# A change to a kernel

A Trainium2 kernel in Tile. Each change is traced through the code before it is run; then its result is given, and at the end why.

## The inputs

From the reference program:

~~~python
D_MODEL = 2048
BATCH = 1
SEQ = 256
DEPTH = 1
A_HEADS = 8
A_HEAD_DIM = 128
A_WIDTH = A_HEADS * A_HEAD_DIM
MOBA_BLOCK = 256
MOBA_TOPK = 3
MOBA_Q_CHUNK = 16
ROPE_THETA = 500000.0
ROPE_DIM = A_HEAD_DIM // 4
R_HEADS = 8
R_KEY_DIM = 128
R_VAL_DIM = 128
R_KWIDTH = R_HEADS * R_KEY_DIM
R_VWIDTH = R_HEADS * R_VAL_DIM
R_CHUNK = 64
N_BRANCH = 2
D_FF = 4 * D_MODEL
D_IN = 3 * A_WIDTH + 2 * R_KWIDTH + 2 * R_VWIDTH + N_BRANCH * D_MODEL
EPS = 1e-6
kernel_name = "hybrid_moba_hgrn2_gated_merge_block"
_drawn_inputs = setup_inputs
def setup_inputs(seed: int = 0) -> dict:
    key = jax.random.key(seed)
    ks = jax.random.split(key, 16)
    f32 = jnp.float32
    def nrm(k, shape, fan_in):
        return jax.random.normal(k, shape, f32) * (fan_in ** -0.5)
    def gain(k, shape):
        return 1.0 + 0.02 * jax.random.normal(k, shape, f32)
    return {
        "x": jax.random.normal(ks[0], (BATCH, SEQ, D_MODEL), f32),
        "w_in": nrm(ks[1], (DEPTH, D_MODEL, D_IN), D_MODEL),
        "b_gate": 0.02 * jax.random.normal(ks[2], (DEPTH, N_BRANCH, D_MODEL), f32),
        "attn_norm_g": gain(ks[3], (DEPTH, D_MODEL)),
        "q_norm_g": gain(ks[4], (DEPTH, A_HEAD_DIM)),
        "k_norm_g": gain(ks[5], (DEPTH, A_HEAD_DIM)),
        "hgrn_lb_logits": 0.5 * jax.random.normal(ks[6], (DEPTH + 1, R_KWIDTH), f32),
        "hgrn_out_norm_g": gain(ks[7], (DEPTH, R_VAL_DIM)),
        "w_up_a": nrm(ks[8], (DEPTH, A_WIDTH, D_MODEL), A_WIDTH),
        "w_up_r": nrm(ks[9], (DEPTH, R_VWIDTH, D_MODEL), R_VWIDTH),
        "w_out": nrm(ks[10], (DEPTH, D_MODEL, D_MODEL), D_MODEL),
        "mlp_norm_g": gain(ks[11], (DEPTH, D_MODEL)),
        "w_mlp1": nrm(ks[12], (DEPTH, D_MODEL, D_FF), D_MODEL),
        "w_mlp2": nrm(ks[13], (DEPTH, D_FF, D_MODEL), D_FF),
    }
def setup_inputs(seed=0):
    import zlib
    import numpy as np
    out = dict(_drawn_inputs(seed))
    spreads = {}
    factors = {'b_gate': 8.0,
     'attn_norm_g': 7.369,
     'q_norm_g': 8.0,
     'k_norm_g': 8.0,
     'hgrn_lb_logits': 2.976,
     'hgrn_out_norm_g': 31.956,
     'mlp_norm_g': 9.127}
    for name, (base, spread) in spreads.items():
        noise = np.random.default_rng([zlib.crc32(name.encode()), seed]).standard_normal(out[name].shape)
        drawn = base * np.exp(spread * noise) if base else spread * noise
        out[name] = jnp.asarray(drawn.astype(out[name].dtype))
    for name, factor in factors.items():
        out[name] = (out[name] * factor).astype(out[name].dtype)
    return out
~~~

## The kernel

This version passes the check below.

~~~python
from contextlib import ExitStack
import numpy as np
import concourse.bass as bass
import concourse.tile as tile
from concourse import mybir
from concourse._compat import with_exitstack
F32 = mybir.dt.float32
F32R = mybir.dt.float32r
I32 = mybir.dt.int32
AF = mybir.ActivationFunctionType
OP = mybir.AluOpType
AX = mybir.AxisListType
P = 128
T = 256
D = 2048
KD = D // P
NH = 8
FF = 8192
EPS = 1e-6
NEG = -1e30
UW = 2048
LEVELS = 8
WARM = 8
@with_exitstack
def layer_kernel(ctx: ExitStack, tc: tile.TileContext, xT, vecs, wv, wm, wg, wu, wo, w1, w2, cf, cm, out):
    nc = tc.nc
    cp = ctx.enter_context(tc.tile_pool(name="const", bufs=1))
    wp = ctx.enter_context(tc.tile_pool(name="weights", bufs=3))
    dp = ctx.enter_context(tc.tile_pool(name="spill", bufs=1, space=bass.MemoryType.DRAM))
    catp = ctx.enter_context(tc.tile_pool(name="cat", bufs=1))
    early = ExitStack()
    pool = {
        "g": early.enter_context(tc.tile_pool(name="gen", bufs=20)),
        "s": early.enter_context(tc.tile_pool(name="small", bufs=3)),
        "m": early.enter_context(tc.tile_pool(name="pmain", bufs=4, space=bass.MemoryType.PSUM)),
        "p": early.enter_context(tc.tile_pool(name="pside", bufs=4, space=bass.MemoryType.PSUM)),
    }
    cnt = [0]
    def uid(s):
        cnt[0] += 1
        return f"{s}_{cnt[0]}"
    def g4(s, shape=(P, 1024), dt=F32):
        return pool["g"].tile(list(shape), dt, tag="g", name=uid(s))
    def s1(s, dt=F32, n=256):
        return pool["s"].tile([P, n], dt, tag=f"s{n}", name=uid(s), bufs=6 if n == 256 else 3)
    def bank(s, where="p"):
        return pool[where].tile([P, 512], F32, tag="b", name=uid(s))
    units = []
    for u in range(16):
        units.append(wv[u])
    for u in range(40):
        units.append(wm[u])
    for u in range(16):
        units.append(wg[u])
    for u in range(16):
        units += [wm[40 + u], wu[u]]
    for u in range(16):
        units.append(wo[u])
    MLP = len(units)
    def rows(k, b):
        half, s, q = k // 8, k // 4 % 2, k % 4
        at = 32 * half + 8 * b
        w = w2[at : at + 8].rearrange("(u s) p f -> s p u f", s=2)[s]
        return w[:, :, q * 512 : (q + 1) * 512]
    split = {}
    raws = {}
    def pieces(u):
        n = 4 if u < 2 else 2 if u < 6 else 1
        w = UW // n
        return [slice(i * w, (i + 1) * w) for i in range(n)]
    def load(u):
        if u >= len(units) or u in raws:
            return
        raws[u] = wp.tile([P, UW], F32, tag="raw", name=f"raw{u}")
        for s in pieces(u):
            if u < 4:
                load_x(u, s)
            nc.sync.dma_start(raws[u][:, s], units[u][:, s])
    xr = []
    def load_x(c, s):
        if s.start == 0:
            xr.append(g4("xr", (P, 4, T)))
        if s.start % 1024 == 0:
            k = slice(s.start // 512, s.start // 512 + 2)
            nc.sync.dma_start(xr[c][:, k, :], xT[c][:, k, :])
    def two_parts(u):
        return [wp.tile([P, UW], F32R, tag=n, name=f"{n}{u}") for n in ("hi", "lo")]
    def cut(u):
        if u >= len(units):
            return
        raw = raws.pop(u)
        hi, lo = two_parts(u)
        for s in pieces(u):
            if u < 4:
                parts_of_x(range(4 * u + s.start // 512, 4 * u + s.stop // 512))
            nc.scalar.activation(hi[:, s], raw[:, s], AF.Copy)
            nc.vector.tensor_sub(lo[:, s], raw[:, s], hi[:, s].bitcast(F32))
        split[u] = (hi, lo)
    AHEAD = 2
    done = [0]
    later = []
    def ahead(u):
        if u < MLP:
            load(u)
            cut(u)
        elif u - MLP < len(later):
            split[u] = later[u - MLP][0]()
    def unit():
        u = done[0]
        done[0] += 1
        ahead(u + AHEAD)
        return split.pop(u)
    side = []
    budget = [0.0]
    def step(allow=2.8):
        budget[0] = min(allow, budget[0] + allow)
        for s in list(side[:2]):
            if budget[0] <= 0:
                break
            c = next(s, None)
            if c is None:
                side.remove(s)
            else:
                budget[0] -= c
    def drain():
        while side:
            for s in list(side):
                if next(s, None) is None:
                    side.remove(s)
    NV = 16 + 16 + 32 + 3 + 16
    vt = cp.tile([P, NV], F32, name="vt")
    nc.scalar.dma_start(vt, vecs)
    warm = pool["g"].tile([P, 512], F32R, tag="g", name="warm")
    nc.vector.memset(warm.bitcast(F32), 0.0)
    pwarm = bank("pwarm")
    for i in range(WARM):
        nc.tensor.matmul(pwarm, warm[:, :P], warm, start=True, stop=True)
    first = cp.tile([P, 1], F32, name="first")
    nc.scalar.activation(first, warm[:, :1].bitcast(F32), AF.Copy)
    for u in range(3):
        load(u)
    ident = cp.tile([P, P], F32, name="ident")
    ahead_consts = pool["s"].tile([P, 768], F32, name="consts", bufs=1)
    cmask = ahead_consts[:, :256]
    rope = ahead_consts[:32, 256:768]
    eye32 = cp.tile([P, 32], I32, name="eye32")
    left = cp.tile([P, 5, 16], I32, name="left")
    def load_consts():
        nc.sync.dma_start(ident, cf[:, :128])
        nc.sync.dma_start(cmask, cf[:, 128:384])
        nc.sync.dma_start(rope, cf[:32, 384:896])
        for b in range(4):
            r = slice(32 * b, 32 * b + 32)
            nc.sync.dma_start(eye32[r], cm[r, 32 * b : 32 * b + 32])
            m = cm[r, 128:].rearrange("p (v c) -> p v c", v=5)
            nc.sync.dma_start(left[r], m[:, :, 16 * b : 16 * b + 16])
    g_in = vt[:, 0:16]
    g_mlp = vt[:, 16:32]
    b_gate = vt[:, 32:64].rearrange("p (a k) -> p a k", a=2)
    g_q, g_k, g_o = (vt[:, 64 + i : 65 + i] for i in range(3))
    lbl = vt[:, 67:83].rearrange("p (a h) -> p a h", a=2)
    ones_r = cp.tile([P, P], F32R, name="ones_r")
    nc.vector.memset(ones_r.bitcast(F32), 1.0)
    ones = cp.tile([P, P], F32, name="ones")
    nc.vector.memset(ones, 1.0)
    eps_t = cp.tile([P, 1], F32, name="eps_t")
    nc.vector.memset(eps_t, EPS)
    lsc_t = cp.tile([P, 1], F32, name="lsc_t")
    nc.vector.memset(lsc_t, float(-0.5 * np.log(128.0)))
    xcat = catp.tile([P, KD, 512], F32R, tag="cat", name="xcat")
    def parts_of_x(ks):
        for k in ks:
            src = xr[k // 4][:, k % 4, :]
            nc.scalar.activation(xcat[:, k, :T], src, AF.Copy, scale=g_in[:, k : k + 1])
            nc.vector.scalar_tensor_tensor(
                xcat[:, k, T:], src, g_in[:, k : k + 1], xcat[:, k, :T].bitcast(F32), op0=OP.mult, op1=OP.subtract
            )
    for u in range(2):
        cut(u)
    def rms_rows(ps, dst, n):
        nc.scalar.activation(dst, ps, AF.Sqrt, scale=1.0 / n, bias=eps_t)
        nc.vector.reciprocal(dst, dst)
    rstd = cp.tile([P, T], F32, name="rstd")
    rcol = cp.tile([P, 2], F32, name="rcol")
    lb = cp.tile([P, 2, NH], F32, name="lb")
    def prepare():
        acc = g4("acc", (P, 4, T))
        for c in range(4):
            if c == 0:
                nc.scalar.activation(acc, xr[0], AF.Square)
            else:
                sq = g4("xsq", (P, 4, T))
                nc.scalar.activation(sq, xr[c], AF.Square)
                nc.vector.tensor_add(acc, acc, sq)
            if c % 2:
                yield 1.2 * c
        ssum = s1("ssum")
        nc.vector.tensor_reduce(ssum, acc.rearrange("p k t -> p t k"), axis=AX.X, op=OP.add)
        yield 1.2
        ps = bank("ps_ss")
        for t in range(2):
            nc.tensor.matmul(ps[:, t : t + 1], ssum[:, t * P : (t + 1) * P], ones[:, :1], start=True, stop=True)
        rms_rows(ps[:, :2], rcol, D)
        ps = bank("ps_ss")
        nc.tensor.matmul(ps[:, :T], ones, ssum, start=True, stop=True)
        rms_rows(ps[:, :T], rstd, D)
        yield 2.2
        lbm = cp.tile([P, NH], F32, name="lbm")
        lbe = cp.tile([P, 2, NH], F32, name="lbe")
        nc.vector.tensor_max(lbm, lbl[:, 0, :], lbl[:, 1, :])
        for i in range(2):
            nc.vector.tensor_sub(lbe[:, i, :], lbl[:, i, :], lbm)
        nc.scalar.activation(lbe, lbe, AF.Exp)
        nc.vector.tensor_add(lbm, lbe[:, 0, :], lbe[:, 1, :])
        nc.vector.reciprocal(lbm, lbm)
        nc.vector.tensor_mul(lb[:, 0, :], lbe[:, 0, :], lbm)
        nc.vector.tensor_scalar(lb[:, 1, :], lb[:, 0, :], -1.0, 1.0, op0=OP.mult, op1=OP.add)
        yield 1.0
    vv, ii = [[g4(n, (P, 1024)) for _ in range(2)] for n in ("v", "i")]
    def leave(c, pst):
        for t in range(2):
            dst = (vv if c < 2 else ii)[t][:, (c % 2) * 512 : (c % 2 + 1) * 512]
            nc.scalar.activation(dst, pst[t], AF.Copy, scale=rcol[:, t : t + 1])
    full = []
    for c in range(4):
        pst = [bank(f"pv{t}", "m") for t in range(2)]
        for q in range(4):
            hi, lo = unit()
            hi, lo = (x.rearrange("p (k f) -> p k f", k=4) for x in (hi, lo))
            for k in range(4):
                kk = 4 * q + k
                for t in range(2):
                    xh = xcat[:, kk, t * P : (t + 1) * P]
                    xl = xcat[:, kk, T + t * P : T + (t + 1) * P]
                    nc.tensor.matmul(pst[t], xh, hi[:, k, :], start=(kk == 0), stop=False)
                    nc.tensor.matmul(pst[t], xh, lo[:, k, :], start=False, stop=False)
                    nc.tensor.matmul(pst[t], xl, hi[:, k, :], start=False, stop=(kk == KD - 1))
            if c == 0 and q == 3:
                load_consts()
                side.append(prepare())
            step(3.6)
            if q == 3 and full:
                leave(*full.pop())
        full.append((c, pst))
    leave(*full.pop())
    def ws(parts, pst=None):
        pst = pst if pst is not None else bank("pw", "m")
        n = len(parts)
        for i, (h, l, cat) in enumerate(parts):
            nc.tensor.matmul(pst, h, cat, start=(i == 0), stop=False)
        for i, (h, l, cat) in enumerate(parts):
            nc.tensor.matmul(pst[:, T:], l, cat[:, :T], start=False, stop=(i == n - 1))
        return pst
    def unit_parts(hi, lo, cats, off=0):
        return [
            (hi[:, off + k * P : off + (k + 1) * P], lo[:, off + k * P : off + (k + 1) * P], c)
            for k, c in enumerate(cats)
        ]
    def summed(pst, dst):
        c = s1("cross")
        nc.scalar.activation(c, pst[:, T:], AF.Copy)
        nc.vector.tensor_add(dst, pst[:, :T], c)
    xcats = [xcat[:, k, :] for k in range(KD)]
    def project(dst):
        pst = ws(unit_parts(*unit(), xcats))
        s = s1("s")
        summed(pst, s)
        nc.vector.tensor_mul(dst, s, rstd)
    def to_parts(dst, src, lo_engine=None):
        nc.scalar.activation(dst[0], src, AF.Copy)
        nc.vector.tensor_sub(dst[1], src, dst[0].bitcast(F32))
    orc = [None] * NH
    oac = [None] * NH
    ro = [None] * 2
    def recur(g, q, f):
        sg = g4("rsg", (P, 4, T))
        nc.scalar.activation(sg, q, AF.Sigmoid)
        nc.scalar.activation(f, f, AF.Sigmoid)
        nc.vector.tensor_mul(q, q, sg)
        yield 1.2
        for h in range(4):
            hh = 4 * g + h
            nc.vector.tensor_scalar(
                f[:, h, :], f[:, h, :], lb[:, 1, hh : hh + 1], lb[:, 0, hh : hh + 1], op0=OP.mult, op1=OP.add
            )
        ks = g4("rks", (P, 4, T))
        nc.vector.tensor_scalar(ks, f, -1.0, 1.0, op0=OP.mult, op1=OP.add)
        sd = g4("rsd", (P, 8, P))
        nc.gpsimd.memset(sd, 0.0)
        near = s1("near").rearrange("p (i t) -> p i t", i=8)
        nc.gpsimd.memset(near, 0.0)
        yield 1.5
        pd = bank("pd")
        for h in range(4):
            for t in range(2):
                for b in range(4):
                    c = slice(t * P + 32 * b, t * P + 32 * b + 32)
                    i = 2 * h + t
                    nc.tensor.matmul(
                        pd[32 * b : 32 * b + 32, i * 32 : (i + 1) * 32], ks[:, h, c], q[:, h, c], start=True, stop=True
                    )
        nc.vector.copy_predicated(
            near,
            eye32[:, None, :].to_broadcast([P, 8, 32]),
            pd[:, :256].rearrange("p (i t) -> p i t", i=8),
        )
        qp = g4("rqp", (P, 4, T))
        nc.vector.tensor_mul(qp, q, f)
        yield 2.3
        sx = g4("rsx", (P, 4, P))
        tot = f.rearrange("p h t -> p (h t)")
        for lv in range(LEVELS):
            h2 = 1 << lv
            nb = P // (2 * h2)
            pd = bank("pd")
            if lv < 7:
                for h in range(4):
                    for t in range(2):
                        i = 2 * h + t
                        if lv < 5:
                            for b in range(4):
                                c = slice(t * P + 32 * b, t * P + 32 * b + 32)
                                rhs = qp[:, h, c].rearrange("p (n a j) -> p n a j", a=2, j=h2)[:, :, 1, :]
                                dst = pd[32 * b : 32 * b + 32, i * 16 : (i + 1) * 16]
                                nc.tensor.matmul(
                                    dst.rearrange("p (n j) -> p n j", j=h2), ks[:, h, c], rhs, start=True, stop=True
                                )
                            continue
                        for n in range(nb):
                            at = n * 2 * h2
                            c = t * P + at
                            nc.tensor.matmul(
                                pd[at : at + h2, i * h2 : (i + 1) * h2],
                                ks[:, h, c : c + h2], qp[:, h, c + h2 : c + 2 * h2], start=True, stop=True,
                            )
                if lv < 5:
                    mk = left[:, lv, :].rearrange("p (n j) -> p n j", j=h2)
                    dst = near.rearrange("p i (n a j) -> p i n a j", a=2, j=h2)[:, :, :, 1, :]
                    nc.vector.copy_predicated(
                        dst,
                        mk[:, None, :, :].to_broadcast([P, 8, 16 // h2, h2]),
                        pd[:, :128].rearrange("p (i n j) -> p i n j", i=8, j=h2),
                    )
                    if lv == 4:
                        for b in range(4):
                            r = slice(32 * b, 32 * b + 32)
                            nc.scalar.activation(sd[r, :, r], near[r], AF.Copy)
                else:
                    for n in range(nb):
                        at = n * 2 * h2
                        nc.scalar.activation(
                            sd[at : at + h2, :, at + h2 : at + 2 * h2],
                            pd[at : at + h2, : 8 * h2].rearrange("p (i j) -> p i j", i=8), AF.Copy,
                        )
                kv = ks.rearrange("p h (n a j) -> p (h n) a j", a=2, j=h2)
                qv = qp.rearrange("p h (n a j) -> p (h n) a j", a=2, j=h2)
                tv = tot.rearrange("p (n a) -> p n a", a=2)
                n = kv.shape[1]
                nc.vector.tensor_mul(kv[:, :, 0, :], kv[:, :, 0, :], tv[:, :, 1:2].to_broadcast([P, n, h2]))
                nc.vector.tensor_mul(qv[:, :, 1, :], qv[:, :, 1, :], tv[:, :, 0:1].to_broadcast([P, n, h2]))
                nt = pool["s"].tile([P, n], F32, tag="tot" if n > 256 else "tots", name=uid("tot"), bufs=2)
                nc.vector.tensor_mul(nt, tv[:, :, 0], tv[:, :, 1])
                tot = nt
                yield 2.2
            else:
                for h in range(4):
                    nc.tensor.matmul(
                        pd[:, h * P : (h + 1) * P], ks[:, h, :P], qp[:, h, P:], start=True, stop=True
                    )
                nc.scalar.activation(sx, pd.rearrange("p (h t) -> p h t", h=4), AF.Copy)
                yield 0.1
        o = g4("ro", (P, 4, T))
        for b in range(2):
            po = bank("po")
            for j in range(2):
                h = 2 * b + j
                hc = slice((4 * g + h) * P, (4 * g + h + 1) * P)
                nc.tensor.matmul(po[:, j * T : j * T + P], ii[0][:, hc], sd[:, 2 * h, :], start=True, stop=True)
                nc.tensor.matmul(po[:, j * T + P : (j + 1) * T], ii[0][:, hc], sx[:, h, :], start=True, stop=False)
                nc.tensor.matmul(
                    po[:, j * T + P : (j + 1) * T], ii[1][:, hc], sd[:, 2 * h + 1, :], start=False, stop=True
                )
            nc.scalar.activation(o[:, 2 * b : 2 * b + 2, :], po.rearrange("p (h t) -> p h t", h=2), AF.Copy)
        ro[g] = o
        yield 0.1
    def head_rms(x, log_scale=0.0):
        sq = g4("sq", (P, 4, T))
        nc.scalar.activation(sq, x, AF.Square)
        yield 0.1
        sh = g4("sqh", (P, 4, T), F32R)
        nc.scalar.activation(sh, sq, AF.Copy)
        sl = g4("sql", (P, 4, T), F32R)
        nc.vector.tensor_sub(sl, sq, sh.bitcast(F32))
        yield 1.2
        for b in range(2):
            pb = bank("pb")
            hs = slice(2 * b, 2 * b + 2)
            nc.tensor.matmul(pb, ones_r, sh[:, hs, :], start=True, stop=False)
            nc.tensor.matmul(pb, ones_r, sl[:, hs, :], start=False, stop=True)
            nc.scalar.activation(
                sq[:, hs, :], pb.rearrange("p (h t) -> p h t", h=2), AF.Ln, scale=1.0 / P, bias=eps_t
            )
        nc.scalar.activation(sq, sq, AF.Exp, scale=-0.5, bias=log_scale)
        yield 0.1
        return sq
    def recur_out(g, sg):
        o = ro[g]
        rs = yield from head_rms(o)
        nc.vector.scalar_tensor_tensor(o, o, g_o, rs, op0=OP.mult, op1=OP.mult)
        nc.vector.tensor_mul(o, o, sg)
        yield 2.3
        for b in range(2):
            oc = g4("orc", (P, 2, 512), F32R)
            to_parts((oc[:, :, :T], oc[:, :, T:]), o[:, 2 * b : 2 * b + 2, :])
            for j in range(2):
                orc[4 * g + 2 * b + j] = oc[:, j, :]
        yield 1.2
    shuf = [(i + 16) % 32 for i in range(32)]
    def rotate(x):
        r = pool["g"].tile([32, 4, T], F32, tag="g", name=uid("rot"))
        nc.vector.stream_shuffle(r, x[:32], shuf)
        nc.vector.tensor_mul(x[:32], x[:32], rope[:, None, :T].to_broadcast([32, 4, T]))
        yield 2.3
        nc.vector.tensor_mul(r, r, rope[:, None, T:].to_broadcast([32, 4, T]))
        nc.vector.tensor_add(x[:32], x[:32], r)
        yield 2.3
    def attend(g, q, k):
        rq = yield from head_rms(q, lsc_t)
        nc.vector.scalar_tensor_tensor(q, q, g_q, rq, op0=OP.mult, op1=OP.mult)
        yield 1.2
        yield from rotate(q)
        rk = yield from head_rms(k)
        nc.vector.scalar_tensor_tensor(k, k, g_k, rk, op0=OP.mult, op1=OP.mult)
        yield 1.2
        yield from rotate(k)
        nmx = pool["s"].tile([P, 8], F32, tag="c8", name=uid("nmx"), bufs=8)
        sm = pool["s"].tile([P, 8], F32, tag="c8", name=uid("sm"), bufs=8)
        pt = []
        l0 = g4("l0", (P, 4, P))
        l1 = g4("l1", (P, 4, T))
        for t, l in ((0, l0), (1, l1)):
            w = (t + 1) * P
            mk = cmask[:, T - w :]
            per = 512 // w
            for b in range(4 // per):
                pl = bank("pl")
                for j in range(per):
                    h = b * per + j
                    nc.tensor.matmul(
                        pl[:, j * w : (j + 1) * w], q[:, h, t * P : (t + 1) * P], k[:, h, :w], start=True, stop=True
                    )
                nc.vector.tensor_add(
                    l[:, b * per : (b + 1) * per, :],
                    pl.rearrange("p (h s) -> p h s", h=per),
                    mk[:, None, :].to_broadcast([P, per, w]),
                )
            c = slice(4 * t, 4 * t + 4)
            nc.vector.tensor_reduce(nmx[:, c], l, axis=AX.X, op=OP.max, negate=True)
            for h in range(4):
                i = 4 * t + h
                nc.scalar.activation(
                    l[:, h, :], l[:, h, :], AF.Exp, bias=nmx[:, i : i + 1], accum_out=sm[:, i : i + 1]
                )
            yield 1.5 * (t + 1)
            nc.vector.reciprocal(sm[:, c], sm[:, c])
            nc.vector.tensor_mul(l, l, sm[:, c][:, :, None].to_broadcast([P, 4, w]))
            yield 0.6 * (t + 1) + 0.2
            for s in range(t + 1):
                ptr = bank("ptr")
                for h in range(4):
                    nc.tensor.transpose(ptr[:, h * P : (h + 1) * P], l[:, h, s * P : (s + 1) * P], ident)
                d = g4("pt", (P, 4, P))
                nc.scalar.activation(d, ptr.rearrange("p (h t) -> p h t", h=4), AF.Copy)
                pt.append(d)
            yield 0.1
        for b in range(2):
            po = bank("po")
            for j in range(2):
                h = 2 * b + j
                hc = slice((4 * g + h) * P, (4 * g + h + 1) * P)
                nc.tensor.matmul(po[:, j * T : j * T + P], vv[0][:, hc], pt[0][:, h, :], start=True, stop=True)
                nc.tensor.matmul(po[:, j * T + P : (j + 1) * T], vv[0][:, hc], pt[1][:, h, :], start=True, stop=False)
                nc.tensor.matmul(po[:, j * T + P : (j + 1) * T], vv[1][:, hc], pt[2][:, h, :], start=False, stop=True)
            oc = g4("oac", (P, 2, 512), F32R)
            to_parts((oc[:, :, :T], oc[:, :, T:]), po.rearrange("p (h t) -> p h t", h=2))
            for j in range(2):
                oac[4 * g + 2 * b + j] = oc[:, j, :]
        yield 1.2
    for g in range(2):
        q = g4("rq", (P, 4, T))
        f = g4("rf", (P, 4, T))
        for d in (q, f):
            for h in range(4):
                project(d[:, h, :])
                step()
        side.append(recur(g, q, f))
    for g in range(2):
        sg = g4("sgr", (P, 4, T))
        for h in range(4):
            project(sg[:, h, :])
            step()
        nc.scalar.activation(sg, sg, AF.Sigmoid)
        side.append(recur_out(g, sg))
    for g in range(2):
        q = g4("aq", (P, 4, T))
        k = g4("ak", (P, 4, T))
        for d in (q, k):
            for h in range(4):
                project(d[:, h, :])
                step()
        side.append(attend(g, q, k))
    ga = []
    for j in range(KD):
        if j % 4 == 0:
            gt = g4("ga", (P, 4, T))
        project(gt[:, j % 4, :])
        ga.append(gt[:, j % 4, :])
        step()
    drain()
    mcat = []
    for j in range(KD):
        gr = s1("gr")
        project(gr)
        sig = nc.scalar.activation(gr, gr, AF.Sigmoid, bias=b_gate[:, 1, j : j + 1])
        with tc.issue_after(sig.ins):
            nc.scalar.activation(ga[j], ga[j], AF.Sigmoid, bias=b_gate[:, 0, j : j + 1])
        hi, lo = unit()
        pr = ws(unit_parts(hi, lo, orc, 1024))
        pa = ws(unit_parts(hi, lo, oac, 0))
        r = s1("r")
        summed(pr, r)
        nc.vector.tensor_mul(r, r, gr)
        a = s1("a")
        summed(pa, a)
        nc.vector.tensor_mul(a, a, ga[j])
        nc.vector.tensor_add(a, a, r)
        if j % 2 == 0:
            mt = g4("mcat", (P, 2, 512), F32R)
        to_parts((mt[:, j % 2, :T], mt[:, j % 2, T:]), a)
        mcat.append(mt[:, j % 2, :])
    x2cats = []
    EIGHTHS = 8
    LAST = EIGHTHS - 1
    ucat = {}
    usum = {}
    upart = {}
    pairs = {}
    sums = [[dp.tile([P, 512], F32, name=f"sum{h}{i}") for i in range(7)] for h in range(2)]
    def raw_of(name, src):
        if name[0] == "w":
            r = wp.tile([P, UW], F32, tag="raw", name=uid(name))
        else:
            r = pool["s"].tile([P, UW], F32, tag="raw2", name=uid(name), bufs=2)
        if len(src.shape) == 2:
            nc.sync.dma_start(r, src)
        else:
            nc.sync.dma_start(r.rearrange("p (u f) -> p u f", u=4), src)
        return r
    def halves(r):
        hi, lo = two_parts(uid("w"))
        nc.scalar.activation(hi, r, AF.Copy)
        nc.vector.tensor_sub(lo, r, hi.bitcast(F32))
        return hi, lo
    def s2(s):
        return pool["s"].tile([P, 2, T], F32, tag="s512", name=uid(s), bufs=4)
    def norm2():
        ps2 = bank("ps_ss2", "p")
        for t in range(2):
            nc.tensor.matmul(ps2[:, t : t + 1], acc2[:, t * P : (t + 1) * P], ones[:, :1], start=True, stop=True)
        nc.vector.tensor_scalar(rcol2, ps2[:, :2], 1.0 / D, EPS, op0=OP.mult, op1=OP.add)
        nc.vector.reciprocal(rcol2, rcol2)
    def first(c, j):
        def prep():
            return halves(raw_of("w1", w1[8 * c + j]))
        def run():
            if j == 0:
                ucat[c] = []
                usum[c] = [g4("uk", (P, 4, T)) for _ in range(2)]
            if j % 2 == 0:
                pairs[c] = pool["m"].tile([P, 2, 512], F32, tag="pair", name=uid("pu"), bufs=2)
            both = pairs[c]
            ws(unit_parts(*unit(), x2cats), both[:, j % 2, :])
            if c == 0 and j == 0:
                norm2()
            if j % 2 == 0:
                return
            cross = s2("cross")
            nc.scalar.activation(cross, both[:, :, T:], AF.Copy)
            t = s2("t")
            nc.vector.tensor_add(t, both[:, :, :T], cross)
            nc.scalar.activation(t, t, AF.Relu)
            u2 = usum[c][j // 4][:, j % 4 - 1 : j % 4 + 1, :]
            nc.scalar.activation(u2, t, AF.Square)
            ut = g4("ucat", (P, 2, 512), F32R)
            ucat[c].append(ut)
            to_parts((ut[:, :, :T], ut[:, :, T:]), u2)
            if j == 7 and c < LAST:
                side_sums(c)
        return prep, run
    def side_sums(c):
        (a1, a2), H = usum.pop(c), slice(0, P)
        L = slice(P, T)
        nc.vector.tensor_add(a2[:, :, L], a1[:, :, L], a2[:, :, L])
        nc.vector.tensor_sub(a1[:, :, L], a1[:, :, H], a1[:, :, L])
        nc.vector.tensor_sub(a1[:, :, H], a2[:, :, L], a1[:, :, H])
        nc.vector.tensor_sub(a2[:, :, H], a2[:, :, H], a1[:, :, H])
        parts = []
        for a in (a2, a1):
            h, l = (g4(n, (P, 4, T), F32R) for n in ("sh", "sl"))
            to_parts((h, l), a)
            parts.append((h, l))
        upart[c] = parts[::-1]
    def of_u(c, half, t):
        r = []
        for k in range(4 * half, 4 * half + 4):
            x = ucat[c][k // 2][:, k % 2, :]
            r.append((x[:, t * P : (t + 1) * P], x[:, T + t * P : T + (t + 1) * P]))
        return r
    def of_sum(c, half, t):
        h, l = upart[c][half]
        return [(h[:, k, t * P : (t + 1) * P], l[:, k, t * P : (t + 1) * P]) for k in range(4)]
    def rows_product(pst, stat, parts, begin, end):
        hi, lo = (w.rearrange("p (u k f) -> p k u f", u=4, k=4) for w in parts)
        for k, (xh, xl) in enumerate(stat):
            nc.tensor.matmul(pst, xh, hi[:, k], start=(begin and k == 0), stop=False)
            nc.tensor.matmul(pst, xh, lo[:, k], start=False, stop=False)
            nc.tensor.matmul(pst, xl, hi[:, k], start=False, stop=(end and k == 3))
    def seven(c, h):
        w = {}
        b1, b2 = 2 * h, 2 * h + 1
        def p_b11():
            w["b11"] = raw_of("b11", rows(2 * c, b1))
            return halves(w["b11"])
        def p_t1():
            w["b12"] = raw_of("b12", rows(2 * c, b2))
            nc.vector.tensor_sub(w["b11"], w["b12"], w["b11"])
            return halves(w["b11"])
        def p_t3():
            w["b22"] = raw_of("w22", rows(2 * c + 1, b2))
            nc.vector.tensor_sub(w["b12"], w["b22"], w["b12"])
            return halves(w["b12"])
        def p_b22():
            return halves(w["b22"])
        def p_t2():
            nc.vector.tensor_sub(w["b11"], w["b22"], w["b11"])
            return halves(w["b11"])
        def p_b21():
            w["b21"] = raw_of("b21", rows(2 * c + 1, b1))
            return halves(w["b21"])
        def p_t4():
            nc.vector.tensor_sub(w["b11"], w["b11"], w["b21"])
            return halves(w["b11"])
        def product(i, stat):
            def run():
                pst = bank(f"ps{i}", "p")
                rows_product(pst, stat(), unit(), True, True)
                r = pool["s"].tile([P, 512], F32, tag="stage", name=uid("stage"), bufs=4)
                nc.scalar.activation(r, pst, AF.Copy)
                if c == 0:
                    nc.gpsimd.dma_start(sums[h][i - 1], r)
                else:
                    nc.gpsimd.dma_start(sums[h][i - 1], r, accum_op=OP.add)
            return run
        return [
            (p_b11, product(1, lambda: of_u(c, 0, 0))),
            (p_t1, product(5, lambda: of_sum(c, 1, 1))),
            (p_t3, product(7, lambda: of_sum(c, 0, 1))),
            (p_b22, product(3, lambda: of_sum(c, 1, 0))),
            (p_t2, product(6, lambda: of_sum(c, 0, 0))),
            (p_b21, product(2, lambda: of_u(c, 1, 0))),
            (p_t4, product(4, lambda: of_u(c, 1, 1))),
        ]
    blocks = [[None] * 4 for _ in range(2)]
    back = []
    totals = {}
    def fetch():
        for h in range(2):
            tiles = [g4("back") for _ in range(4)]
            totals[h] = [t[:, i : i + 512] for t in tiles for i in (0, 512)][:7]
            for i in range(7):
                nc.gpsimd.dma_start(totals[h][i], sums[h][i])
        for i in range(4):
            t = g4("x2", (P, 4, T))
            nc.gpsimd.dma_start(t, kept[i])
            back.append(t)
    def combine(h):
        r1, r2, r3, r4, r5, r6, r7 = totals[h]
        nc.vector.tensor_add(r6, r1, r6)
        nc.vector.tensor_add(r1, r1, r2)
        nc.vector.tensor_add(r3, r3, r5)
        nc.vector.tensor_add(r3, r3, r6)
        nc.vector.tensor_add(r7, r7, r6)
        nc.vector.tensor_sub(r4, r7, r4)
        nc.vector.tensor_add(r5, r7, r5)
        for t, (x, y) in enumerate(((r1, r3), (r4, r5))):
            blocks[t][2 * h], blocks[t][2 * h + 1] = x, y
    def turn(b):
        for j in range(4):
            ptr = bank("pt", "p")
            for t in range(2):
                nc.tensor.transpose(ptr[:, t * P : (t + 1) * P], blocks[t][b][:, j * P : (j + 1) * P], ident)
            d = back[b][:, j, :]
            nc.vector.tensor_add(d, ptr[:, :T], d)
            (nc.scalar if j % 2 else nc.sync).dma_start(out[4 * b + j], d)
    ends = {}
    def closing(b, h):
        def prep():
            return halves(raw_of("w2", rows(2 * LAST + h, b)))
        def run():
            if h == 0:
                if b % 2 == 0:
                    two = pool["m"].tile([P, 2, 512], F32, tag="pair", name=uid("pz"), bufs=2)
                    ends[b] = [two[:, t, :] for t in range(2)]
                else:
                    ends[b] = [bank(f"pz{t}", "p") for t in range(2)]
            parts = unit()
            for t in range(2):
                rows_product(ends[b][t], of_u(LAST, h, t), parts, h == 0, h == 1)
            if b == 0 and h == 0:
                fetch()
            if h == 1:
                if b % 2 == 0:
                    combine(b // 2)
                for t in range(2):
                    d = blocks[t][b]
                    nc.vector.tensor_add(d, ends[b][t], d)
                    nc.scalar.activation(d, d, AF.Copy, scale=rcol2[:, t : t + 1])
            elif b > 0:
                turn(b - 1)
        return prep, run
    work = [first(0, j) for j in range(8)]
    for c in range(LAST):
        f = [first(c + 1, j) for j in range(8)]
        s7 = seven(c, 0) + seven(c, 1)
        for name in "fssfssfssfssfssfsfsfss":
            work.append((f if name == "f" else s7).pop(0))
    work += [closing(b, h) for b in range(4) for h in range(2)]
    later.extend(work)
    x2 = []
    for c in range(4):
        t = g4("x2", (P, 4, T))
        nc.gpsimd.dma_start(t, xT[c])
        x2.append(t)
    x2cat = catp.tile([P, KD, 512], F32R, tag="cat", name="x2cat")
    acc2 = cp.tile([P, T], F32, name="acc2")
    for j in range(KD):
        pst = ws(unit_parts(*unit(), mcat))
        d = x2[j // 4][:, j % 4, :]
        nc.vector.tensor_add(d, pst[:, :T], d)
        nc.vector.tensor_add(d, pst[:, T:], d)
        nc.scalar.activation(x2cat[:, j, :T], d, AF.Copy, scale=g_mlp[:, j : j + 1])
        nc.vector.scalar_tensor_tensor(
            x2cat[:, j, T:], d, g_mlp[:, j : j + 1], x2cat[:, j, :T].bitcast(F32), op0=OP.mult, op1=OP.subtract
        )
        if j == 0:
            nc.scalar.activation(acc2, d, AF.Square)
        else:
            sq = s1("sq2")
            nc.scalar.activation(sq, d, AF.Square)
            nc.vector.tensor_add(acc2, acc2, sq)
    rcol2 = cp.tile([P, 2], F32, name="rcol2")
    kept = dp.tile([4, P, 4, T], F32, name="kept")
    x2cats.extend(x2cat[:, k, :] for k in range(KD))
    for c in range(4):
        nc.gpsimd.dma_start(kept[c], x2[c])
    early.close()
    pool["g"] = ctx.enter_context(tc.tile_pool(name="gen2", bufs=16))
    pool["s"] = ctx.enter_context(tc.tile_pool(name="small2", bufs=3))
    pool["m"] = ctx.enter_context(tc.tile_pool(name="ppair", bufs=2, space=bass.MemoryType.PSUM))
    pool["p"] = ctx.enter_context(tc.tile_pool(name="pone", bufs=4, space=bass.MemoryType.PSUM))
    for _, run in work:
        run()
    turn(3)
def _consts():
    pos = np.arange(T, dtype=np.float32)
    inv = np.float32(500000.0) ** (-np.arange(0, 32, 2, dtype=np.float32) / np.float32(32))
    ang = (pos[:, None] * inv[None, :].astype(np.float32)).astype(np.float32)
    cos, sin = np.cos(ang).astype(np.float32).T, np.sin(ang).astype(np.float32).T
    cf = np.zeros((P, 896), np.float32)
    cf[:, :128] = np.eye(P, dtype=np.float32)
    i = np.arange(P)
    cf[:, 256:384] = np.where(i[None, :] <= i[:, None], 0.0, NEG)
    cf[:32, 384:640] = np.concatenate([cos, cos])
    cf[:32, 640:896] = np.concatenate([-sin, sin])
    cm = np.zeros((P, 128 + 5 * 64), np.int32)
    cm[:, :128] = np.eye(P)
    for lv in range(5):
        h = 1 << lv
        for c in range(64):
            b = (c // h) * 2 * h
            cm[b : b + h, 128 + 64 * lv + c] = 1
    return cf, cm
def _ws(w):
    k, f = w.shape
    return np.ascontiguousarray(w.reshape(k // P, P, f // P, P).transpose(2, 1, 0, 3))
def kernel(**inputs):
    import concourse.bacc as bacc
    from concourse.bass_utils import run_bass_kernel_spmd
    a = {n: np.asarray(v) for n, v in inputs.items()}
    w_in = a["w_in"][0]
    cols = {}
    at = 0
    for n, w in zip(("qa", "ka", "va", "qr", "fr", "ir", "gr", "ga", "gb"), [1024] * 7 + [2048] * 2):
        cols[n] = w_in[:, at : at + w]
        at += w
    wv = np.concatenate([cols["va"], cols["ir"]], axis=1)
    wv = wv.reshape(4, 4, P, 4, 512).transpose(3, 0, 2, 1, 4).reshape(16, P, UW)
    tiles = {n: _ws(cols[n]).reshape(-1, P, UW) for n in ("qa", "ka", "qr", "fr", "gr", "ga", "gb")}
    wm = np.concatenate(
        [tiles[n][4 * g : 4 * g + 4] for g in range(2) for n in ("qr", "fr")]
        + [tiles["gr"]]
        + [tiles[n][4 * g : 4 * g + 4] for g in range(2) for n in ("qa", "ka")]
        + [tiles["gb"]]
    )
    wu = np.stack([_ws(a["w_up_a"][0]), _ws(a["w_up_r"][0])], axis=2).reshape(16, P, UW)
    wo = _ws(a["w_out"][0]).reshape(16, P, UW)
    w1 = _ws(a["w_mlp1"][0]).reshape(64, P, UW)
    w2 = _ws(a["w_mlp2"][0]).reshape(16, P, 4, UW)
    w2 = np.ascontiguousarray(w2.reshape(16, P, 2, 2, UW).transpose(2, 0, 3, 1, 4)).reshape(64, P, UW)
    vecs = np.concatenate(
        [
            a["attn_norm_g"].reshape(16, P).T,
            a["mlp_norm_g"].reshape(16, P).T,
            a["b_gate"].reshape(32, P).T,
            a["q_norm_g"].reshape(P, 1),
            a["k_norm_g"].reshape(P, 1),
            a["hgrn_out_norm_g"].reshape(P, 1),
            a["hgrn_lb_logits"].reshape(16, P).T,
        ],
        axis=1,
    )
    xT = a["x"][0].T.reshape(4, 4, P, T).transpose(0, 2, 1, 3)
    cf, cm = _consts()
    arrays = {
        "xT": xT, "vecs": vecs, "wv": wv, "wm": wm, "wg": tiles["ga"], "wu": wu, "wo": wo,
        "w1": w1, "w2": w2, "cf": cf, "cm": cm,
    }
    arrays = {n: np.ascontiguousarray(v) for n, v in arrays.items()}
    nc = bacc.Bacc("TRN2", target_bir_lowering=False, num_devices=1)
    args = [
        nc.dram_tensor(n, v.shape, mybir.dt.from_np(v.dtype), kind="ExternalInput").ap() for n, v in arrays.items()
    ]
    out = nc.dram_tensor("out", (16, P, T), F32, kind="ExternalOutput").ap()
    with tile.TileContext(nc) as tc:
        layer_kernel(tc, *args, out)
    r = run_bass_kernel_spmd(nc, [arrays], core_ids=[0])
    got = np.asarray(r.results[0]["out"])
    return np.ascontiguousarray(got.reshape(D, T).T)[None]
~~~

## The check

Each version is built for the chip and then run in the instruction-level simulator with its race detector on. The run must end, and the outputs must be finite and agree with the reference within bounds. A version can fail by a data race, a semaphore race, a deadlock, NaN or inf, wrong values, a read of memory that it has not written, or a refusal by the build. The simulator fills memory that was never written with NaN and refuses most reads of bytes that still belong to an earlier tile. Tile gives a tile its slot at its first write; tiles of one tag take their slots in the order in which the code first writes them, while other ready work may be reordered; a deadlock over slots is found when the kernel is built.

## Change 1, to the kernel above

~~~diff
--- before.py
+++ after.py
@@ -99,16 +99,21 @@
     AHEAD = 2
     done = [0]
     later = []
-    def ahead(u):
-        if u < MLP:
-            load(u)
-            cut(u)
-        elif u - MLP < len(later):
-            split[u] = later[u - MLP][0]()
+    def stage_of(m, name):
+        if 0 <= m < len(later) and name in later[m]:
+            return later[m][name]()
     def unit():
         u = done[0]
         done[0] += 1
-        ahead(u + AHEAD)
+        m = u - MLP
+        stage_of(m + 3, "add")
+        if u + AHEAD < MLP:
+            load(u + AHEAD)
+            cut(u + AHEAD)
+        else:
+            split[u + AHEAD] = stage_of(m + 2, "split")
+        stage_of(m + 5, "load5")
+        stage_of(m + 4, "load")
         return split.pop(u)
     side = []
     budget = [0.0]
@@ -545,7 +550,7 @@
     usum = {}
     upart = {}
     pairs = {}
-    sums = [[dp.tile([P, 512], F32, name=f"sum{h}{i}") for i in range(7)] for h in range(2)]
+    sums = [dp.tile([P, 7, 512], F32, name=f"sum{h}") for h in range(2)]
     def raw_of(name, src):
         if name[0] == "w":
             r = wp.tile([P, UW], F32, tag="raw", name=uid(name))
@@ -570,20 +575,22 @@
         nc.vector.tensor_scalar(rcol2, ps2[:, :2], 1.0 / D, EPS, op0=OP.mult, op1=OP.add)
         nc.vector.reciprocal(rcol2, rcol2)
     def first(c, j):
-        def prep():
-            return halves(raw_of("w1", w1[8 * c + j]))
+        w = {}
+        def load():
+            w["w"] = raw_of("w1", w1[8 * c + j])
         def run():
             if j == 0:
                 ucat[c] = []
                 usum[c] = [g4("uk", (P, 4, T)) for _ in range(2)]
             if j % 2 == 0:
                 pairs[c] = pool["m"].tile([P, 2, 512], F32, tag="pair", name=uid("pu"), bufs=2)
-            both = pairs[c]
-            ws(unit_parts(*unit(), x2cats), both[:, j % 2, :])
+            ws(unit_parts(*unit(), x2cats), pairs[c][:, j % 2, :])
+        def post():
             if c == 0 and j == 0:
                 norm2()
             if j % 2 == 0:
                 return
+            both = pairs[c]
             cross = s2("cross")
             nc.scalar.activation(cross, both[:, :, T:], AF.Copy)
             t = s2("t")
@@ -596,7 +603,7 @@
             to_parts((ut[:, :, :T], ut[:, :, T:]), u2)
             if j == 7 and c < LAST:
                 side_sums(c)
-        return prep, run
+        return {"load": load, "split": lambda: halves(w["w"]), "run": run, "post": post}
     def side_sums(c):
         (a1, a2), H = usum.pop(c), slice(0, P)
         L = slice(P, T)
@@ -628,60 +635,50 @@
     def seven(c, h):
         w = {}
         b1, b2 = 2 * h, 2 * h + 1
-        def p_b11():
-            w["b11"] = raw_of("b11", rows(2 * c, b1))
-            return halves(w["b11"])
-        def p_t1():
-            w["b12"] = raw_of("b12", rows(2 * c, b2))
-            nc.vector.tensor_sub(w["b11"], w["b12"], w["b11"])
-            return halves(w["b11"])
-        def p_t3():
-            w["b22"] = raw_of("w22", rows(2 * c + 1, b2))
-            nc.vector.tensor_sub(w["b12"], w["b22"], w["b12"])
-            return halves(w["b12"])
-        def p_b22():
-            return halves(w["b22"])
-        def p_t2():
-            nc.vector.tensor_sub(w["b11"], w["b22"], w["b11"])
-            return halves(w["b11"])
-        def p_b21():
-            w["b21"] = raw_of("b21", rows(2 * c + 1, b1))
-            return halves(w["b21"])
-        def p_t4():
-            nc.vector.tensor_sub(w["b11"], w["b11"], w["b21"])
-            return halves(w["b11"])
-        def product(i, stat):
+        def l(name, half, b):
+            def load():
+                w[name] = raw_of(name, rows(2 * c + half, b))
+            return load
+        def less(dst, x, y):
+            def add():
+                nc.vector.tensor_sub(w[dst], w[x], w[y])
+            return add
+        def product(i, stat, of, **stages):
+            at = {}
             def run():
-                pst = bank(f"ps{i}", "p")
-                rows_product(pst, stat(), unit(), True, True)
+                at["p"] = bank(f"ps{i}", "p")
+                rows_product(at["p"], stat(), unit(), True, True)
+            def post():
                 r = pool["s"].tile([P, 512], F32, tag="stage", name=uid("stage"), bufs=4)
-                nc.scalar.activation(r, pst, AF.Copy)
+                nc.scalar.activation(r, at["p"], AF.Copy)
                 if c == 0:
-                    nc.gpsimd.dma_start(sums[h][i - 1], r)
+                    nc.gpsimd.dma_start(sums[h][:, i - 1, :], r)
                 else:
-                    nc.gpsimd.dma_start(sums[h][i - 1], r, accum_op=OP.add)
-            return run
+                    nc.gpsimd.dma_start(sums[h][:, i - 1, :], r, accum_op=OP.add)
+            return {"split": lambda: halves(w[of]), "run": run, "post": post, **stages}
         return [
-            (p_b11, product(1, lambda: of_u(c, 0, 0))),
-            (p_t1, product(5, lambda: of_sum(c, 1, 1))),
-            (p_t3, product(7, lambda: of_sum(c, 0, 1))),
-            (p_b22, product(3, lambda: of_sum(c, 1, 0))),
-            (p_t2, product(6, lambda: of_sum(c, 0, 0))),
-            (p_b21, product(2, lambda: of_u(c, 1, 0))),
-            (p_t4, product(4, lambda: of_u(c, 1, 1))),
+            product(1, lambda: of_u(c, 0, 0), "b11", load=l("b11", 0, b1)),
+            product(3, lambda: of_sum(c, 1, 0), "w22", load=l("w22", 1, b2)),
+            product(5, lambda: of_sum(c, 1, 1), "b11", load5=l("b12", 0, b2), add=less("b11", "b12", "b11")),
+            product(7, lambda: of_sum(c, 0, 1), "b12", add=less("b12", "w22", "b12")),
+            product(6, lambda: of_sum(c, 0, 0), "w22", add=less("w22", "w22", "b11")),
+            product(2, lambda: of_u(c, 1, 0), "b21", load=l("b21", 1, b1)),
+            product(4, lambda: of_u(c, 1, 1), "b21", add=less("b21", "w22", "b21")),
         ]
     blocks = [[None] * 4 for _ in range(2)]
     back = []
     totals = {}
     def fetch():
         for h in range(2):
-            tiles = [g4("back") for _ in range(4)]
-            totals[h] = [t[:, i : i + 512] for t in tiles for i in (0, 512)][:7]
-            for i in range(7):
-                nc.gpsimd.dma_start(totals[h][i], sums[h][i])
+            totals[h] = []
+            for i in range(0, 7, 2):
+                n = min(2, 7 - i)
+                t = g4("back")
+                nc.gpsimd.dma_start(t[:, : n * 512].rearrange("p (i f) -> p i f", i=n), sums[h][:, i : i + n, :])
+                totals[h] += [t[:, k * 512 : (k + 1) * 512] for k in range(n)]
         for i in range(4):
             t = g4("x2", (P, 4, T))
-            nc.gpsimd.dma_start(t, kept[i])
+            nc.sync.dma_start(t, kept[i])
             back.append(t)
     def combine(h):
         r1, r2, r3, r4, r5, r6, r7 = totals[h]
@@ -704,8 +701,9 @@
             (nc.scalar if j % 2 else nc.sync).dma_start(out[4 * b + j], d)
     ends = {}
     def closing(b, h):
-        def prep():
-            return halves(raw_of("w2", rows(2 * LAST + h, b)))
+        w = {}
+        def load():
+            w["w"] = raw_of("w2", rows(2 * LAST + h, b))
         def run():
             if h == 0:
                 if b % 2 == 0:
@@ -716,6 +714,9 @@
             parts = unit()
             for t in range(2):
                 rows_product(ends[b][t], of_u(LAST, h, t), parts, h == 0, h == 1)
+            if (b, h) in turns:
+                turn(turns[b, h])
+        def post():
             if b == 0 and h == 0:
                 fetch()
             if h == 1:
@@ -725,14 +726,13 @@
                     d = blocks[t][b]
                     nc.vector.tensor_add(d, ends[b][t], d)
                     nc.scalar.activation(d, d, AF.Copy, scale=rcol2[:, t : t + 1])
-            elif b > 0:
-                turn(b - 1)
-        return prep, run
+        return {"load": load, "split": lambda: halves(w["w"]), "run": run, "post": post}
+    turns = {(2, 0): 0, (2, 1): 1, (3, 1): 2}
     work = [first(0, j) for j in range(8)]
     for c in range(LAST):
         f = [first(c + 1, j) for j in range(8)]
         s7 = seven(c, 0) + seven(c, 1)
-        for name in "fssfssfssfssfssfsfsfss":
+        for name in "fssfssfssfs" * 2:
             work.append((f if name == "f" else s7).pop(0))
     work += [closing(b, h) for b in range(4) for h in range(2)]
     later.extend(work)
@@ -766,10 +766,15 @@
     early.close()
     pool["g"] = ctx.enter_context(tc.tile_pool(name="gen2", bufs=16))
     pool["s"] = ctx.enter_context(tc.tile_pool(name="small2", bufs=3))
+    pool["p"] = ctx.enter_context(tc.tile_pool(name="pone", bufs=4, space=bass.MemoryType.PSUM))
     pool["m"] = ctx.enter_context(tc.tile_pool(name="ppair", bufs=2, space=bass.MemoryType.PSUM))
-    pool["p"] = ctx.enter_context(tc.tile_pool(name="pone", bufs=4, space=bass.MemoryType.PSUM))
-    for _, run in work:
-        run()
+    post = None
+    for item in work:
+        item["run"]()
+        if post:
+            post()
+        post = item["post"]
+    post()
     turn(3)
 def _consts():
     pos = np.arange(T, dtype=np.float32)
~~~

### Trace

1. Hunks in order.
 - `ahead` is replaced by `stage_of` and staged calls in `unit()`: raw loads, adds and splits of later items (tags raw, raw2, hi, lo).
 - `sums` goes from 14 DRAM tiles of [P,512] to 2 of [P,7,512].
 - `first` is cut into load, split, run and post. The line `both = pairs[c]` moves from run to post (tag pair, PSUM).
 - `seven` gets a new order of products, new in-place subtractions, and separate load, add, split, run and post.
 - `fetch` uses fewer, wider DMAs; `kept` is read on the sync queue.
 - `closing` gets load, split, run and post; `turns` moves three of the `turn` calls into runs.
 - The pattern becomes `"fssfssfssfs" * 2`.
 - Pools pone and ppair swap order.
 - The final loop calls an item's post after the next item's run.

2. Staging indices. MLP = 16+40+16+32+16 = 120. At unit m = u-120 the code runs add of m+3, split of m+2, load5 of m+5, load of m+4, in that order. So item i is loaded at unit i-4 (load5 at i-5), added at i-3 and split at i-2. Item 0 is loaded at u=116 and split at u=118 into `split[120]`. `later` is extended before the wo loop (u=104 to 119), so both calls find it. At u=117 the last `load(119)`/`cut(119)` occurs; u=118 takes the else branch. Past the end, `stage_of` returns None and nobody pops that entry. This closes.

3. Arithmetic of `seven`. Each half is 11 items from base B: s at B+1, 2, 4, 5, 7, 8, 10.
 - b11 is loaded at B-3 and split at B-1. w22 is loaded at B-2 and split at B. b12 is loaded at B-1.
 - Unit B+1: b11 = b12-b11 (T1), split at B+2.
 - Unit B+2: b12 = w22-b12 (T3), split at B+3.
 - Unit B+4: w22 = w22-b11 (T2), split at B+5. b21 is loaded at B+4, split at B+6.
 - Unit B+7: b21 = w22-b21 (T4), split at B+8.
 These are the four old values, each computed after the last read of what it overwrites. The index i and the stationary part of each product also match the old pairing. The values close.

4. Slots for raws. raw2 has 2: b11 lives from B-3 to B+4, b12 from B-1 to B+3, so b21 at B+4 takes b12's slot. The next half's b11 comes at B+8, after b11's last read at B+4; its b12 comes at B+10, after b21's split at B+8. raw has 3: w22 lives from B-2 to B+7, beside f weights that each live two units. For the first eight items at most two or three weights are held, since a split precedes the load in the same unit. No cycle of slots shows.

5. PSUM space. pone is 4 tiles of one bank; ppair is 2 tiles of [P,2,512] F32, that is 4 KiB or two banks each. The total is 8 banks, as before; the swap changes addresses.

6. Can a post read something that the next run has replaced? The loop is `item["run"]()`, then `post()` of the previous item, then `post = item["post"]`. For `product`, the bank is kept in its own `at`, so that is private. For `closing`, `ends` is keyed by b and the next b has another key. For `first`, post does `both = pairs[c]` where the key is only c.

7. Run the first trips with c = 0.
 - Item 0 (j=0): `pairs[0]` = tile A; half 0 of A written.
 - Item 1 (j=1): `ws` writes half 1 of A; then post of item 0 runs `norm2` and returns.
 - Item 2 (j=2): `if j % 2 == 0: pairs[c] = pool["m"].tile(...)` makes `pairs[0]` = tile B, and `ws` writes `B[:, 0, :]`. Only now does post of item 1 run, with j=1 odd, so it goes past the return and binds `both` to B, not A.
 It then issues `nc.scalar.activation(cross, both[:, :, T:], AF.Copy)`, which reads both halves of B.

8. Who writes `B[:, 1, :]` before that read? Its only writer is `ws` in item 3, issued after. Tile keeps the program's read-before-write order, so the matmul of item 3 is made to wait for the read and not the reverse. B is the second pair tile, in its own slot of two banks, and its second bank has had no write by B. Those banks held tiles of the earlier, closed PSUM pools, whose matmuls left data there. So the read meets another tile's bytes, or unwritten ones.

9. Does the initial block really have adjacent f items? `work = [first(0, j) for j in range(8)]` is eight in a row, so posts of j = 1, 3, 5 all read the next pair. For j = 7 the next item is first(1,0), whose key is 1, so `pairs[0]` is still the pair of 6 and 7. A middle trip, c ≥ 1: in "fssfss..." an s item follows every f, so the odd post precedes the next even run. Only the first block is hit.

10. Remaining places, briefly. `side_sums(c)` comes in post of f 7, before the s items of that c: the item between is an f, or the last s. In `closing`, `turn(0)` at (2,0), `turn(1)` at (2,1) and `turn(2)` at (3,1) each follow the post that fills their blocks: post of (1,1) runs after the run of (2,0) but before (2,1), and post of (2,1) before (3,1). `fetch` covers 2+2+2+1 = 7 sums per half. `kept` was written long before, and Tile orders the DMA. These close.

11. Weighing. The mistaken binding in post is certain on every schedule, and it is met at item 2, long before any final value. Even were the bytes readable, blocks 0, 2 and 4 of the first MLP chunk would be wrong; but the read of an unwritten bank half comes first. No slot cycle or semaphore fault shows ahead of it. The forecast is a refused read of memory not written by its tile.

Verdict before the run: it reads memory that it has not written, or goes out of bounds (chance of passing: 3 in 100).

### Result

The version read memory that it had not written, or went out of bounds.

~~~text
RuntimeError: Attempt to read data for psum tensor pu_546_6568 (id: 184) accessed memory that's potentially conflicting with
  - ptr_321_4070 (line 47, id: 114)
~~~

## Trying a fix

Steps 7 and 8 found it. `pu_546_6568` is a pair tile from `first`, read before its second half is written; `ptr_321_4070` is a transpose bank made in `attend`, whose bytes still lie there. The post needs the tile of its own run. `product` and `closing` already keep theirs.

~~~diff
--- before.py
+++ after.py
@@ -585,5 +585,6 @@
             if j % 2 == 0:
                 pairs[c] = pool["m"].tile([P, 2, 512], F32, tag="pair", name=uid("pu"), bufs=2)
-            ws(unit_parts(*unit(), x2cats), pairs[c][:, j % 2, :])
+            w["pair"] = pairs[c]
+            ws(unit_parts(*unit(), x2cats), w["pair"][:, j % 2, :])
         def post():
             if c == 0 and j == 0:
@@ -591,5 +592,5 @@
             if j % 2 == 0:
                 return
-            both = pairs[c]
+            both = w["pair"]
             cross = s2("cross")
             nc.scalar.activation(cross, both[:, :, T:], AF.Copy)
~~~

Each item's `w` is its own, so the post of j = 1 reads the tile that items 0 and 1 filled, while item 2 writes the other of the two pair slots. The tile after that waits for this read, which the code issues earlier, so no cycle arises. PSUM stays at 8 banks. At `fetch` the gen2 pool holds 12 new tiles and 4 of `ucat`, exactly 16. A fault hidden in the new staging is the remaining risk, and a small one. Chance of passing: 90 in 100.

The patched version passed the check.

The pass confirms that each odd post now reads the pair its own two items filled, and that no other fault in the change stops the check; the patched version was not run on a chip. The patch cures the fault with no added wait in the code, and gives up neither the deferred posts nor the staging. The run tests the remaining hunks together, so none is proven alone.

## Why change 1 failed

The rule comes from the loop: the next item's `run` executes before the previous item's `post`, so what `post` reads must still be bound to its own item or pair. For `pairs`, which every second item of one c rebinds, a key of c alone does not give that. In the original kernel `both = pairs[c]` stood in the same `run` as the second half's `ws`, before any rebinding.

A chip would be harmed (not run): for j = 1 the code puts the product of item 2 into block 0 and feeds whatever the bank held into block 1.

The trace in hindsight. Steps 6 to 8 decided it: the shared key, the rebinding at item 2 and the unwritten half 1. Step 8's origin of the bytes, a tile of the closed PSUM pools, is borne out by the message. Step 9's limit to the first block holds: in `"fssfssfssfs" * 2` each f is followed by an s.

One conclusion in step 11 is incomplete: "blocks 0, 2 and 4 of the first MLP chunk would be wrong" names only half of the blocks. Each misbound `post` writes two blocks, `j % 4 - 1 : j % 4 + 1`, so the posts of j = 1, 3 and 5 spoil blocks 0 to 5, six in all. Step 1 is also inexact where it says that `turns` moves three `turn` calls into runs: they already stood in `run` and only move to later runs.

Steps 2, 3, 4 and 10 hold on the printed code, and the patched version, which leaves all of their lines as they were, passed. The trace named no second fault.

To carry over. When an item's epilogue is deferred until after the next item's main part, check that no run in between rebinds a name that the epilogue reads, and keep the value per item or pair where one does. A key shared by several items is sound only while its binding stays the same, as that of `usum[c]` does; trace the order where two items sharing the key are adjacent.
